# A change to a kernel

A Trainium2 kernel in Tile. Each change is traced through the code before it is run; then its result is given, and at the end why.

## The inputs

From the reference program:

~~~python
D_MODEL = 1024
BATCH = 1
SEQ = 512
DEPTH = 4
CTX_LEN = 256
GRID_W = 64
N_MIXERS = 3
N_CONV_LAYERS = (DEPTH + 2) // N_MIXERS
N_RWKV_LAYERS = (DEPTH + 1) // N_MIXERS
N_ATTN_LAYERS = DEPTH // N_MIXERS
CONV_WIDTH = 31
RWKV_HEAD = 64
RWKV_HEADS = D_MODEL // RWKV_HEAD
DECAY_LORA = 64
ICLR_LORA = 64
ATTN_HEAD = 128
ATTN_Q_HEADS = D_MODEL // 64
ATTN_KV_HEADS = ATTN_Q_HEADS // 2
ATTN_GROUP = ATTN_Q_HEADS // ATTN_KV_HEADS
ATTN_QW = ATTN_Q_HEADS * ATTN_HEAD
ATTN_KVW = ATTN_KV_HEADS * ATTN_HEAD
Q_BLOCK = 128
ROPE_THETA = 10000.0
AXIS_DIM = ATTN_HEAD // 2
NORM_EPS = 1e-6
LN_EPS = 1e-5
GN_EPS = 64e-5
kernel_name = "hybrid_conv_rwkv7_gqa_prefix_dit"
~~~

The reference program's inputs, by name, type and shape:

~~~text
x: float32 [1, 512, 1024]
c: float32 [1, 1024]
ctx: float32 [1, 256, 1024]
c_ctx: float32 [1024]
norm_g: float32 [4, 1024]
mod_w: float32 [4, 1024, 3072]
mod_b: float32 [4, 3072]
conv_w_in: float32 [2, 1024, 3072]
conv_dw: float32 [2, 31, 1024]
conv_db: float32 [2, 1024]
conv_ln_g: float32 [2, 1024]
conv_ln_b: float32 [2, 1024]
conv_w_out: float32 [2, 1024, 1024]
rwkv_mu: float32 [1, 6, 1024]
rwkv_w_r: float32 [1, 1024, 1024]
rwkv_w_k: float32 [1, 1024, 1024]
rwkv_w_v: float32 [1, 1024, 1024]
rwkv_w_g: float32 [1, 1024, 1024]
rwkv_w0: float32 [1, 2, 1024]
rwkv_w1: float32 [1, 2, 1024, 64]
rwkv_w2: float32 [1, 2, 64, 1024]
rwkv_a0: float32 [1, 2, 1024]
rwkv_a1: float32 [1, 2, 1024, 64]
rwkv_a2: float32 [1, 2, 64, 1024]
rwkv_k_k: float32 [1, 1024]
rwkv_k_a: float32 [1, 1024]
rwkv_r_k: float32 [1, 16, 64]
rwkv_ln_g: float32 [1, 1024]
rwkv_ln_b: float32 [1, 1024]
rwkv_w_o: float32 [1, 1024, 1024]
attn_w_in: float32 [1, 1024, 6144]
attn_q_g: float32 [1, 128]
attn_k_g: float32 [1, 128]
attn_w_out: float32 [1, 2048, 1024]
final_g: float32 [1024]
~~~

## The kernel

This version passes the check below. Parts that the changes do not touch are left out, as marked.

~~~python
from contextlib import ExitStack
import numpy as np
import concourse.bass as bass
import concourse.tile as tile
from concourse import mybir
F32 = mybir.dt.float32
F32R = mybir.dt.float32r
AF = mybir.ActivationFunctionType
ALU = mybir.AluOpType
AX = mybir.AxisListType
PSUM = bass.MemoryType.PSUM
DRAM = bass.MemoryType.DRAM
D = 1024
P = 128
NT = D // P
CTX = 256
SEQ = 512
TOK = CTX + SEQ
# ... lines 19 to 42 left out
class Trunk:
# ... lines 44 to 53 left out
    def vector_groups(self):
# ... lines 55 to 80 left out
        self.VT = self.cp.tile([P, r], F32, name="VT")
# ... lines 82 to 93 left out
            ps = self.ps_s.tile([P, 512], F32, tag="sm", name="vps")
# ... lines 95 to 108 left out
    def mm3(self, segs, w, x, kt, m0=0, m=P, k0=0, first=True, last=True):
        nc = self.nc
        (wh, wl), (xh, xl) = w, x
        for k in range(kt):
            for i, (a, b) in enumerate(((wh, xh), (wh, xl), (wl, xh))):
                for ps, ts in segs:
                    nc.tensor.matmul(ps, a[:, k, m0:m0 + m], b[k0 + k][:, ts],
                                     start=first and k == 0 and i == 0,
                                     stop=last and k == kt - 1 and i == 2)
    def modulation(self, i, w=512):
        nc = self.nc
        modT = self.modT[i]
        b = self.vbase[f"mod_b{i}"]
# ... lines 122 to 128 stand in the diff
                                  .rearrange("(k p) c -> p k c", p=P))
                for k in range(4):
                    nc.tensor.matmul(ps[32 * k:32 * k + 32, :w], self.sc[:, h * 4 + k, :], raw[:, k, :],
                                     start=h == 0, stop=h == 1)
# ... lines 133 to 139 stand in the diff
            nc.vector.tensor_tensor(out=modT[:, t, :], in0=pt[:, 0:2 * nq].rearrange("p (q t) -> p q t", t=2),
                                    in1=self.VT[:, b + t.start:b + t.stop].unsqueeze(2).to_broadcast([P, nq, 2]), op=ALU.add)
            if 2 * half <= n < 4 * half:
                h = slice(t.start - NT, t.stop - NT)
# ... lines 144 to 152 left out
        self.stat_ps = self.ps_b.tile([P, 1024], F32, tag="big", name="stat")
        self.stat_segs = [(0, CTX, SEQ)] if lat_only else [(0, CTX, SEQ), (512, 0, CTX)]
    def stat_add(self, m):
        nc = self.nc
        sq = self.scratch("sq")
        for o, t0, n in self.stat_segs:
# ... lines 159 to 161 left out
    def stat_end(self):
        nc = self.nc
        self.rpool = ExitStack()
        rp = self.rpool.enter_context(self.tc.tile_pool(name="rp", bufs=1, side="right"))
        self.R = R = rp.tile([P, TOK], F32, tag="R", name="R", bufs=1)
        for o, t0, n in self.stat_segs:
# ... lines 168 to 184 left out
    def conv_layer(self, i, j, lat_only, filler):
# ... lines 186 to 200 left out
        with tc.tile_pool(name="cv", bufs=1) as cv, tc.tile_pool(name="cd", bufs=1, space=DRAM) as cd:
# ... lines 202 to 207 left out
                ps = self.ps_b.tile([P, 1024], F32, tag="big", name="cps")
# ... lines 209 to 211 left out
            for m in range(NT):
                pb = project(1, m)
                pa = project(0, m)
# ... lines 215 to 237 left out
            for m in range(NT):
                pg = project(2, m)
                sg = cv.tile([P, TOK], F32, tag="sg", name="sg", bufs=2)
# ... lines 241 to 245 left out
            pm = self.ps_b.tile([P, 1024], F32, tag="big", name="pm")
            pq = self.ps_b.tile([P, 1024], F32, tag="big", name="pq")
            for m in range(NT):
                sq = self.tp.tile([P, 783], F32, tag="sq", name="sqy")
# ... lines 250 to 265 left out
            for m in range(NT):
                z = cv.tile([P, max(width, TOK)], F32, tag="yp", name="z", bufs=3)[:, :TOK]
                sg = cv.tile([P, TOK], F32, tag="sg", name="sg2", bufs=2)
# ... lines 269 to 280 left out
    def out_proj(self, i, w_out, y, segs):
# ... lines 282 to 284 left out
        for m in range(NT):
            w = self.wload(w_out[:, m * P:(m + 1) * P], NT, P, nc.gpsimd)
            ps = self.ps_b.tile([P, 1024], F32, tag="big", name="ops")
            self.mm3([(ps[:, 512 * s:512 * s + n], slice(t0, t0 + n)) for s, t0, n in segs], w, y, NT)
# ... lines 289 to 293 left out
                self.stat_add(m)
        if i < DEPTH - 1:
            self.stat_end()
# ... lines 297 to 303 stand in the diff
        self.dx = keep("dx")
        for m in range(NT):
            nc.sync.dma_start(self.dx[m][:, :CTX], self.xc[m])
            nc.sync.dma_start(self.dx[m][:, CTX:], self.xl[m])
        with tc.tile_pool(name="rk", bufs=1) as rk:
            self.T = [rk.tile([P, TOK], F32, name=f"T{d}", tag=f"T{d}") for d in range(2)]
            for d in range(2):
                z = slice(64, 128) if d == 0 else slice(0, 64)
# ... lines 312 to 316 left out
            for sl, h in ((0, slice(0, 64)), (1, slice(64, 128))):
# ... lines 318 to 320 left out
                nc.vector.tensor_scalar(out=self.MS[h, o + 1, :], in0=ka[h], scalar1=0.5, scalar2=None, op0=ALU.mult)
            self.KB = rk.tile([P, 2, NT], F32, name="KB")
            nc.vector.tensor_scalar(out=self.KB[:, 0, :], in0=ka, scalar1=-1.0, scalar2=2.0, op0=ALU.mult, op1=ALU.add)
# ... lines 324 to 334 stand in the diff
            nc.sync.dma_start(self.xc[m], self.dx[m][:, :CTX])
            nc.sync.dma_start(self.xl[m], self.dx[m][:, CTX:])
        with ExitStack() as c3:
            self.open_pools(c3)
            hp = c3.enter_context(tc.tile_pool(name="yp", bufs=1))
# ... lines 340 to 342 left out
            for k in range(NT):
                t = self.tp.tile([P, TOK + 1], F32, tag="gt", name="gt")
# ... lines 345 to 355 left out
            for m in range(NT):
                w = self.wload(I["rwkv_w_g"][0][:, m * P:(m + 1) * P], NT, P, nc.gpsimd)
                pg = self.ps_b.tile([P, 1024], F32, tag="big", name="pg")
# ... lines 359 to 363 left out
                bv = self.tp.tile([P, TOK], F32, tag="yb", name="yb")
                nc.sync.dma_start(bv, self.dbv[m])
                for o, t0, n in ((0, 0, CTX), (512, CTX, SEQ)):
                    pr = self.ps_s.tile([P, 512], F32, tag="sm", name="pr")
# ... lines 368 to 371 left out
                nc.gpsimd.tensor_tensor(out=y, in0=y, in1=bv, op=ALU.add)
                nc.vector.tensor_tensor(out=y, in0=y, in1=g, op=ALU.mult)
                nc.scalar.activation(yh[:, m, :], y, AF.Copy)
# ... lines 375 to 385 stand in the diff
        def norm(m):
            for z in (0, CTX + 1, W - 1):
                nc.gpsimd.memset(H[m][:, z:z + 1], 0.0)
            for s, o, t0, n in segs:
                hs = H[m][:, 1 + o:1 + o + n]
                nc.vector.scalar_tensor_tensor(out=hs, in0=self.xs(m, s), scalar=self.gs[i][:, m, s:s + 1],
                                               in1=self.R[:, t0:t0 + n], op0=ALU.mult, op1=ALU.mult)
                nc.scalar.activation(hs, hs, AF.Identity, bias=self.shift_c(i, m, s))
            t = self.tp.tile([P, 783], F32, tag="sq", name="nb")
            nc.gpsimd.tensor_tensor(out=t[:, :W - 2], in0=H[m][:, 0:W - 2], in1=H[m][:, 2:W], op=ALU.add)
            nc.vector.scalar_tensor_tensor(out=XX[m], in0=t[:, :W - 2], scalar=0.5, in1=H[m][:, 1:W - 1],
# ... lines 397 to 403 stand in the diff
                                           in1=H[k][:, 1:W - 1], op0=ALU.mult, op1=ALU.add)
        def plain(n, k, tag="mt"):
            t = self.tp.tile([P, 783], F32, tag=tag, name=tag, bufs=1 if tag == "mt" else 2)[:, :W - 2]
# ... lines 407 to 422 left out
        mk, mv, mr = (Mix(n) for n in (2, 3, 0))
# ... lines 424 to 429 left out
        fp = c1.enter_context(tc.tile_pool(name="f1", bufs=1))
        self.mark("L1lora")
        def project(w, x):
            ps = self.ps_b.tile([P, 1024], F32, tag="big", name="pps")
            self.mm3([(ps[:, 0:CTX], slice(0, CTX)), (ps[:, 512:1024], slice(CTX + 1, CTX + 1 + SEQ))], w, x, NT)
            return ps
        psegs = [(0, 0, CTX), (512, CTX, SEQ)]
        def evac(dst, ps, f):
            for o, t0, n in psegs:
                f(dst[:, t0:t0 + n], ps[:, o:o + n], t0, n)
        def lora(n, name, done):
# ... lines 441 to 447 stand in the diff
                    nc.tensor.matmul(ps[:, o:o + n_], wr[:, k, :], t[:, t0:t0 + n_], start=k == 0, stop=k == NT - 1)
                if k == NT - 1:
                    done(ps)
                if k % 2:
# ... lines 452 to 458 stand in the diff
                if m + 2 < NT:
# ... lines 460 to 468 stand in the diff
                    post(m - 1, prev)
                prev = st
            return lambda: post(NT - 1, prev)
        HA, HB = slice(0, 64), slice(64, 128)
        AL = fp.tile([P, TOK], F32, name="AL")
        def decay_done(ps):
# ... lines 475 to 477 left out
        def rate_done(ps):
            evac(AL, ps, lambda d, p, t0, n: nc.scalar.activation(d, p, AF.Copy))
        def gate_lerp():
# ... lines 481 to 488 stand in the diff
        def k_body(m, ps):
            k = self.tp.tile([P, TOK], F32, tag="t", name="k")
            evac(k, ps, lambda d, p, t0, n: nc.scalar.activation(d, p, AF.Copy))
            for n, h in ((1, HA), (0, HB)):
                nc.sync.dma_start(self.dF[m][h, n, :], k[h])
            kp = fp.tile([P, TOK], F32, tag="f0", name="kp", bufs=2)
            nc.gpsimd.tensor_scalar(out=kp, in0=k, scalar1=self.vec("k_k")[:, m:m + 1], scalar2=0.0, op0=ALU.mult, op1=ALU.add)
            sq = self.tp.tile([P, TOK], F32, tag="sq", name="ksq")
            nc.scalar.activation(sq, kp, AF.Square)
# ... lines 498 to 504 stand in the diff
                nc.scalar.activation(rn[:, t0:t0 + n], pn[:, o:o + n], AF.Sqrt, bias=self.eps_k)
            nc.vector.reciprocal(rn, rn)
# ... lines 507 to 531 stand in the diff
                    nc.tensor.matmul(pa[:, o:o + n], A2[w, m * P:(m + 1) * P], AL[w, t0:t0 + n], start=True, stop=True)
                    nc.scalar.activation(t[:, t0:t0 + n], pa[:, o:o + n], AF.Tanh, scale=0.5,
                                         bias=self.a0h[:, d * NT + m:d * NT + m + 1])
                nc.sync.dma_start(self.dF[m][:, 4 + d, :], t)
                ta.append(t)
            k = self.tp.tile([P, TOK], F32, tag="mt2", name="kl", bufs=1)
            for n, h in ((1, HA), (0, HB)):
                nc.sync.dma_start(k[h], self.dF[m][h, n, :])
            q = self.tp.tile([P, TOK], F32, tag="sq", name="q")
            nc.vector.scalar_tensor_tensor(out=q, in0=k, scalar=self.vec("r_k")[:, m:m + 1], in1=r, op0=ALU.mult, op1=ALU.mult)
            u = fp.tile([P, TOK], F32, tag="f2", name="u")
            nc.gpsimd.tensor_tensor(out=u, in0=ta[0], in1=ta[1], op=ALU.add)
            nc.vector.tensor_scalar(out=u, in0=u, scalar1=self.KB[:, 1, m:m + 1], scalar2=self.KB[:, 0, m:m + 1],
                                    op0=ALU.mult, op1=ALU.add)
# ... lines 546 to 603 stand in the diff
            Rw = RW[2 * d + p % 2]
            if h == 0:
                z = 64 if d == 0 else 0
                cc = slice(p * P, (p + 1) * P)
# ... lines 608 to 614 stand in the diff
            pz = sm("pz")
            for j in range(3):
# ... lines 617 to 623 stand in the diff
            yield
            pc = sm("pc")
# ... lines 626 to 636 stand in the diff
                yield
                share.tensor_tensor(out=F[:, sl, :], in0=F[:, sl, :], in1=M, op=ALU.mult)
# ... lines 639 to 658 stand in the diff
            G["R", h, d], G["DC", h, d], G["BK", h, d] = R, DC, BK
# ... lines 660 to 666 stand in the diff
                if u % 2 == 0:
                    pg[u] = sm("pg").rearrange("p (e c) -> p e c", c=2 * P)
                nc.tensor.matmul(pg[u - u % 2][:, u % 2, :], BK[:, u].rearrange("p s t -> p (s t)"), ARP[:, :, u, :], start=True, stop=True)
            def mask(u):
                nc.vector.tensor_tensor(out=GM[:, :, u:u + 2, :].rearrange("p g e c -> p e g c"),
# ... lines 672 to 683 left out
            mask(2)
            gram(4)
# ... lines 686 to 692 stand in the diff
                pt[u] = sm("pt").rearrange("p (e c) -> p e c", c=P)
                for e in range(3):
                    nc.tensor.transpose(pt[u][:, e, :], BK[:, u + e].rearrange("p s t -> p (s t)"), ident)
            mask(4)
            u0 = (h * 2 + d) * NQ
            for hd, rows in ((0, A), (1, B)):
                r0, g = hd * C, 2 * hd
                nc.sync.dma_start(G["gw"][hd][:, u0:u0 + NQ], GM[r0:r0 + 32, g])
                nc.sync.dma_start(G["gn"][hd][:, u0:u0 + NQ], GM[r0 + 32:r0 + C, g, :, 32:C])
                nc.sync.dma_start(GM[rows, g], G["A", h, d][rows])
            turn(0)
            yield
            nc.scalar.activation(BKT[:, 0:3, :], pt[0][:, 0:3], AF.Copy)
            turn(3)
            yield
# ... lines 708 to 721 stand in the diff
            yield
            for d in range(2):
                for w0, n in ((0, 4), (4, 3)):
                    pt = aux("pv").rearrange("p (e c) -> p e c", c=P)
                    for e in range(n):
                        w = w0 + e
                        nc.tensor.transpose(pt[:, e, :], V[:, w * C:(w + 2) * C], ident)
                    yield
                    na = min(n, NQ - w0)
                    nc.vector.tensor_copy(VT[B, d, w0:w0 + na, 0:C], pt[B, 0:na, 0:C])
                    b0 = 1 if w0 == 0 else 0
                    nc.scalar.activation(VT[A, d, w0 + b0 - 1:w0 + n - 1, C:2 * C], pt[A, b0:n, C:2 * C], AF.Copy)
                    if d == 0 and w0:
# ... lines 735 to 760 stand in the diff
                yield
                nc.vector.tensor_tensor(out=Ti[0:96, j + 1:32, 0:c], in0=Ti[0:96, j + 1:32, 0:c], in1=o, op=ALU.add)
                yield
            nc.vector.tensor_copy(inst[0:96], Ti[0:96].rearrange("p a b -> p b a"))
            td = ds.tile([4, 24, 32, 32], F32, tag="td", name="td")
# ... lines 766 to 772 stand in the diff
                    nc.sync.dma_start(TP[rows], td[hb].rearrange("u s t -> s u t"))
                c0 = (hb % 2) * 32
                nc.sync.dma_start(Tt[rows, :, c0:c0 + 32], ttd[hb].rearrange("u s t -> s u t"))
            G["TP"] = TP
            yield
        def inverse64(p, G):
            X = TP = G["TP"]
            Tt, LO = G["Tt"], G["LO"]
# ... lines 781 to 790 left out
            def keep(g):
                for r0 in (32, 96):
                    r = slice(r0, r0 + 32)
                    nc.vector.tensor_copy(X[r, g * 12:g * 12 + 12, :], px[g][r, 0:384].rearrange("p (u c) -> p u c", c=32))
            def right(g):
# ... lines 796 to 801 left out
            def store(g):
                for r0 in (0, 64):
                    r = slice(r0, r0 + 32)
                    nc.scalar.activation(Tt[r, g * 12:g * 12 + 12, 32:64], px[g][r, 0:384].rearrange("p (u c) -> p u c", c=32), AF.Copy)
            for g in range(2):
                yield from left(g)
                yield
                keep(g)
                yield
                yield from right(g)
                yield
                store(g)
# ... lines 814 to 828 stand in the diff
                if i:
# ... lines 830 to 839 stand in the diff
                tu = (h * 2 + d) * NQ + q
                for own in (A, B):
                    nc.tensor.matmul(pc[own, 1, :], Tt[own, tu, :], Z[own], start=True, stop=True)
                yield
                nc.scalar.activation(VT[A, d, q, 0:C], pc[A, 1, :], AF.Copy)
                nc.scalar.activation(VT[B, d, q, C:2 * C], pc[B, 1, :], AF.Copy)
                yield
                if i < 11:
                    for hd, own in ((0, A), (1, B)):
                        nc.tensor.matmul(pc[own, 2, :], BKT[:, q, hc(hd)], VT[:, d, q, hc(hd)], start=True, stop=True)
# ... lines 850 to 869 left out
        def centre(p, G):
            O = G["O"]
            n = CTX
            pm, sq = {}, {}
            os = [O[:, t * n:(t + 1) * n] for t in range(3)]
            def mean(t):
                pm[t] = aux("gm")
                nc.tensor.matmul(pm[t][:, :n], self.blk, os[t], start=True, stop=True)
# ... lines 878 to 884 stand in the diff
                nc.tensor.matmul(pm[t][0:2, :n], blk2, sq[t], start=True, stop=True)
            def keep(t):
                vr = sq[t][0:2]
                nc.scalar.activation(vr, pm[t][0:2, :n], AF.Copy, scale=1.0 / C)
                nc.sync.dma_start(self.dvar[2 * p:2 * p + 2, t * n:(t + 1) * n], vr)
            for unit in ((mean, 0), (take, 0), (mean, 1), (take, 1, square, 0), (), (var, 0), (keep, 0, square, 1), (mean, 2),
                         (take, 2), (var, 1), (keep, 1, square, 2), (), (var, 2), (keep, 2)):
# ... lines 892 to 896 left out
        def named(g, label):
            while True:
                self.mark(label)
                try:
                    v = next(g)
                except StopIteration:
                    return
                yield v
# ... lines 905 to 915 left out
        def stream():
            for n in range(-2, len(quarters)):
                for s in range(18):
                    for slots, g in ((GRAMS, gg[n:n + 1] if n >= 0 else []), (FEATS, fg[n + 1:n + 2]), (DECAYS, fg[n + 2:n + 3])):
                        if s in slots and g:
# ... lines 921 to 926 stand in the diff
        IB, IE = 7, 49
        def side(p):
            nxt = 0 <= p + 1 < NT
            G = GS[p + 1] if nxt else None
            early, late = {}, {}
            def run(g, slots, plan):
                for s in slots:
                    plan.setdefault(s, []).append(lambda g=g: next(g, None))
            if nxt:
# ... lines 936 to 945 left out
                run(i64, I64A, late)
            if 0 <= p < NT:
                run(GS[p]["i64"], I64B, late)
            if 1 <= p < NT:
                run(named(centre(p - 1, GS[p - 1]), f"centre{p - 1}"), CEN, late)
            for s in range(72):
                for plan in (early, late):
                    for f in plan.get(s, ()):
                        f()
# ... lines 955 to 962 stand in the diff
                for s in range(72 if p < NT else LAG):
                    c = chain.get(p if s >= LAG else p - 1)
                    if c:
                        next(c[s % 2])
                    next(Y)
                    if c:
                        next(c[s % 2])
                    next(X, None)
                    next(Y)
            for _ in named(centre(NT - 1, GS[NT - 1]), f"centre{NT - 1}"):
                pass
    def open_x(self):
        self.xpool = ExitStack()
        self.xcpool = ExitStack()
        xp = self.xpool.enter_context(self.tc.tile_pool(name="xp", bufs=1, side="right"))
        self.xl = [xp.tile([P, SEQ], F32, name=f"xl{m}", tag=f"xl{m}") for m in range(NT)]
        xc = self.xcpool.enter_context(self.tc.tile_pool(name="xcp", bufs=1, side="right"))
        self.xc = [xc.tile([P, CTX], F32, name=f"xc{m}", tag=f"xc{m}") for m in range(NT)]
    def xs(self, m, s):
        return self.xc[m] if s else self.xl[m]
    def open_pools(self, c):
        self.ps_b = c.enter_context(self.tc.tile_pool(name="ps_b", bufs=3, space=PSUM))
        self.ps_s = c.enter_context(self.tc.tile_pool(name="ps_s", bufs=2, space=PSUM))
        self.wp = c.enter_context(self.tc.tile_pool(name="wp", bufs=3))
# ... lines 987 to 992 stand in the diff
        for m in range(NT):
            self.nc.sync.dma_start(self.dumps[name][m * P:(m + 1) * P, :], self.xs(m, s))
    def build(self, ctx):
        nc, tc, I = self.nc, self.tc, self.I
        self.cp = cp = ctx.enter_context(tc.tile_pool(name="const", bufs=1))
        C = cp.tile([P, C_END], F32, name="C")
# ... lines 999 to 1010 left out
        self.sc = self.scpool.enter_context(tc.tile_pool(name="scp", bufs=1, side="right")).tile([P, NT, 32], F32, name="sc")
# ... lines 1012 to 1015 left out
        with ExitStack() as c0:
# ... lines 1017 to 1023 left out
            with tc.tile_pool(name="vr", bufs=8) as self.vp, tc.tile_pool(name="xin", bufs=3) as xin:
# ... lines 1025 to 1031 left out
                rp = self.rpool.enter_context(tc.tile_pool(name="rp", bufs=1, side="right"))
                self.R = rp.tile([P, TOK], F32, tag="R", name="R", bufs=1)
                st = xin.tile([P, TOK // P], F32, name="st", tag="st", bufs=1)
                rps = self.ps_b.tile([P, 1024], F32, tag="big", name="rps")
                for t in range(TOK // P):
# ... lines 1037 to 1042 left out
                        ps = self.ps_s.tile([P, 512], F32, tag="sm", name="xps")
# ... lines 1044 to 1049 left out
                    sq = xin.tile([P, D], F32, name="sq", bufs=1)
# ... lines 1051 to 1065 left out
            def fill():
# ... lines 1067 to 1075 left out
        with tc.tile_pool(name="dr", bufs=1, space=DRAM) as dr:
# ... lines 1077 to 1093 left out
    def final(self, c3):
        nc, tc = self.nc, self.tc
        self.mark("final")
        fp = c3.enter_context(tc.tile_pool(name="fp", bufs=2))
# ... lines 1098 to 1100 left out
            ps = self.ps_b.tile([P, D], F32, tag="big", name="fps")
# ... lines 1102 to 1110 left out
    def attn_layer(self, i):
        nc, tc, I = self.nc, self.tc, self.I
        HD, QW, KVW = 128, 2048, 1024
        SCALE = HD ** -0.5
        w_in, w_out = I["attn_w_in"][0], I["attn_w_out"][0]
        with ExitStack() as c:
            self.ps_b = c.enter_context(tc.tile_pool(name="aps_b", bufs=2, space=PSUM))
            sm = c.enter_context(tc.tile_pool(name="aps_s", bufs=1, space=PSUM))
# ... lines 1119 to 1123 left out
            wp = c.enter_context(tc.tile_pool(name="awp", bufs=3))
            self.wp, self.raw_bufs = wp, 1
            pp = c.enter_context(tc.tile_pool(name="app", bufs=4))
            self.scratch = lambda tag: pp.tile([P, TOK], F32, tag="P", name=tag)
            PJ = lambda name: sm.tile([P, 512], F32, tag="pj", name=name, bufs=2)
# ... lines 1129 to 1132 left out
            ahead = {("k", 0): halves(QW)}
# ... lines 1134 to 1195 left out
            def turned(raw, tiles, hd, hi, lo):
                pt = PJ("kt").rearrange("p (e c) -> p e c", c=P)
# ... lines 1198 to 1201 left out
            def keys(g):
# ... lines 1203 to 1206 left out
                ws = ahead.pop(("k", g), None) or halves(QW + g * 256)
# ... lines 1208 to 1221 left out
            def values(g):
                self.mark(f"L2v{g}")
                ws = halves(QW + KVW + g * 256)
# ... lines 1225 to 1230 left out
            def queries(g, kv):
# ... lines 1232 to 1235 left out
                ws = halves(g * 512 + kv * 256)
# ... lines 1237 to 1260 left out
            def out(g):
                if g == 3:
                    self.stat_begin(True)
                OG = [st8["O", 4 * g + n] for n in range(4)]
# ... lines 1265 to 1276 left out
            def scores(N, pair):
# ... lines 1278 to 1280 left out
                for qt in (2 * pair, 2 * pair + 1):
                    qs = slice(qt * P, (qt + 1) * P)
                    ps = self.ps_b.tile([P, 1024], F32, tag="big", name="sps")
# ... lines 1284 to 1286 left out
                    st = ap.tile([P, 4], F32, tag="st", name="st", bufs=4)
# ... lines 1288 to 1294 left out
            def attend(N, pair):
# ... lines 1296 to 1298 left out
                if pair == 0:
                    st8["O", N] = tuple(ap.tile([P, SEQ], F32R, tag=f"OG{e}{N % 4}", name="OG") for e in range(2))
                po = sm.tile([P, 256], F32, tag="po", name="po", bufs=1)
                for k2 in range(3):
                    pt = sm.tile([P, 4, P], F32, tag="pt", name="ptp", bufs=1)
# ... lines 1304 to 1306 left out
                            nc.tensor.transpose(pt[:, 2 * e + q, :], st8["P", N, 2 * pair + q][:, kt * P:(kt + 1) * P], self.ident)
# ... lines 1308 to 1316 left out
                nc.vector.scalar_tensor_tensor(out=og, in0=po, scalar=0.5, in1=st8["G", N][:, cc], op0=ALU.mult, op1=ALU.mult)
# ... lines 1318 to 1375 left out
~~~

## The check

Each version is built for the chip and then run in the instruction-level simulator with its race detector on. The run must end, and the outputs must be finite and agree with the reference within bounds. A version can fail by a data race, a semaphore race, a deadlock, NaN or inf, wrong values, a read of memory that it has not written, or a refusal by the build. The simulator fills memory that was never written with NaN and refuses most reads of bytes that still belong to an earlier tile. Tile gives a tile its slot at its first write; tiles of one tag take their slots in the order in which the code first writes them, while other ready work may be reordered; a deadlock over slots is found when the kernel is built.

## Change 1, to the kernel above

~~~diff
--- before.py
+++ after.py
@@ -122,7 +122,7 @@
         half, nq = D // 2 // w, w // P
         order = [x * 2 * half + y for h in range(2) for x in (0, 1) for y in range(h * half, h * half + half)]
         for n in order + list(range(4 * half, 6 * half)):
-            ps = self.ps_s.tile([P, 512], F32, tag="sm", name="mps")
+            ps, pt = self.mod_ps()
             for h in range(2):
                 raw = self.mp.tile([P, 4, w], F32, tag="mraw", name="mraw", bufs=self.mbufs)
                 nc.sync.dma_start(raw, self.I["mod_w"][i][h * 512:(h + 1) * 512, n * w:(n + 1) * w]
@@ -133,7 +133,7 @@
                 yield
             row = self.mp.tile([P, w], F32, tag="mrow", name="mrow")
             nc.scalar.activation(row, ps[:, :w], AF.Copy)
-            pt = self.ps_s.tile([P, 512], F32, tag="sm", name="mpt")
+            pt = pt()
             for q in range(nq):
                 nc.tensor.matmul(pt[:, 2 * q:2 * q + 2], row[:, q * P:(q + 1) * P], self.pick, start=True, stop=True)
             t = slice(nq * n, nq * n + nq)
@@ -297,7 +297,7 @@
     def rwkv_layer(self, i, dr):
         nc, tc, I = self.nc, self.tc, self.I
         keep = lambda n: [dr.tile([P, TOK], F32, name=f"{n}{m}", tag=f"{n}{m}") for m in range(NT)]
-        self.dv, self.dbv, self.dy = (keep(n) for n in ("dv", "dbv", "dy"))
+        self.dv, self.db, self.dbv, self.dy = (keep(n) for n in ("dv", "db", "dbv", "dy"))
         self.dgx = [dr.tile([P, TOK + 1], F32, name=f"dgx{m}", tag=f"dgx{m}") for m in range(NT)]
         self.dF = [dr.tile([P, 6, TOK], F32, name=f"dF{m}", tag=f"dF{m}") for m in range(NT)]
         self.dvar = dr.tile([2 * NT, TOK], F32, name="dvar", tag="dvar")
@@ -324,11 +324,15 @@
             nc.vector.tensor_scalar(out=self.KB[:, 1, :], in0=ka, scalar1=0.5, scalar2=None, op0=ALU.mult)
             self.a0h = rk.tile([P, 2 * NT], F32, name="a0h")
             nc.vector.tensor_scalar(out=self.a0h, in0=self.vec("a0", 2), scalar1=0.5, scalar2=None, op0=ALU.mult)
+            cv = ExitStack()
+            self.ps_b = cv.enter_context(tc.tile_pool(name="ps_v", bufs=2, space=PSUM))
+            self.wp = cv.enter_context(tc.tile_pool(name="wpv", bufs=3))
+            self.vt = cv.enter_context(tc.tile_pool(name="vt", bufs=1))
+            self.raw_bufs = 2
             with ExitStack() as c1:
-                self.open_pools(c1)
-                self.rwkv_features(i, c1)
+                vproj = self.rwkv_features(i, c1, cv)
             with ExitStack() as c2:
-                self.rwkv_scan(c2)
+                self.rwkv_scan(c2, cv, vproj)
         self.mark("L1y")
         self.open_x()
         for m in range(NT):
@@ -375,11 +379,19 @@
                 nc.vector.tensor_tensor(out=yl[:, m, :], in0=y, in1=yh.bitcast(F32)[:, m, :], op=ALU.subtract)
             self.out_proj(i, I["rwkv_w_o"][0], ([yh[:, m, :] for m in range(NT)], [yl[:, m, :] for m in range(NT)]),
                           self.segs_of(False))
-    def rwkv_features(self, i, c1):
+    def rwkv_features(self, i, c1, cv):
         nc, tc, I = self.nc, self.tc, self.I
+        W, MB = TOK + 3, 8
+        xp = cv.enter_context(tc.tile_pool(name="x1", bufs=MB))
+        self.tp = c1.enter_context(tc.tile_pool(name="tp1", bufs=2))
+        ps_x = c1.enter_context(tc.tile_pool(name="ps_x", bufs=1, space=PSUM, side="right"))
+        both = lambda tag, name: ps_x.tile([P, 1024], F32, tag=tag, name=name)
+        def mod_ps():
+            t = both("fill", "mps")
+            return t[:, 0:512], lambda: t[:, 512:1024]
+        self.mod_ps = mod_ps
         hp = c1.enter_context(tc.tile_pool(name="h1", bufs=1))
         self.mark("L1norm")
-        W, MB = TOK + 3, 9
         H = [hp.tile([P, W], F32, name=f"H{m}", tag=f"H{m}") for m in range(NT)]
         XX = [hp.tile([P, W - 2], F32, name=f"XX{m}", tag=f"XX{m}") for m in range(NT)]
         segs = [(0, CTX + 1, CTX, SEQ), (1, 0, 0, CTX)]
@@ -397,7 +409,6 @@
                                            op0=ALU.mult, op1=ALU.subtract)
         self.mp, self.mbufs = c1.enter_context(tc.tile_pool(name="mp1", bufs=1)), 1
         mod3 = self.modulation(DEPTH - 1, 256)
-        xp = c1.enter_context(tc.tile_pool(name="x1", bufs=MB))
         mu = self.vec("mu", 6)
         def lerp(t, n, k):
             nc.vector.scalar_tensor_tensor(out=t, in0=XX[k], scalar=mu[:, n * NT + k:n * NT + k + 1],
@@ -441,7 +452,7 @@
             wr = fp.tile([P, NT, P], F32, tag="lw", name="lraw")
             for d in range(2):
                 nc.sync.dma_start(wr[:, :, 64 * d:64 * d + 64], I[name][0][d].rearrange("(k p) c -> p k c", p=P))
-            ps = self.ps_b.tile([P, 1024], F32, tag="big", name="lps")
+            ps = both("fill", "lps")
             for k in range(NT):
                 t = plain(n, k)
                 for o, t0, n_ in ((0, 0, CTX), (512, CTX + 1, SEQ)):
@@ -452,7 +463,7 @@
                     yield
         def wcol(name, m):
             return self.wload(I[name][0][:, m * P:(m + 1) * P], NT, P, nc.vector)
-        def phase(label, name, x, nxt, body, post, ahead):
+        def phase(label, name, x, nxt, body, post, ahead, pulls):
             self.mark(label)
             for m in range(NT):
                 w = ahead.pop(0)
@@ -460,9 +471,8 @@
                     ahead.append(wcol(name, m + 2))
                 ps = project(w, (x.h, x.l))
                 st = body(m, ps)
-                for f in fillers[:1]:
-                    if next(f, f) is f:
-                        fillers.pop(0)
+                for _ in range(pulls):
+                    next(fill, None)
                 if nxt is not None:
                     nxt.step()
                 if m:
@@ -481,8 +491,12 @@
             for k in range(NT):
                 nc.sync.dma_start(self.dgx[k], plain(5, k))
                 yield
-        fillers = [lora(1, "rwkv_w1", decay_done), lora(4, "rwkv_a1", rate_done),
-                   mod3, gate_lerp()]
+        def filler():
+            yield from lora(1, "rwkv_w1", decay_done)
+            yield from lora(4, "rwkv_a1", rate_done)
+            yield from mod3
+            yield from gate_lerp()
+        fill = filler()
         ahead = [wcol("rwkv_w_k", 0), wcol("rwkv_w_k", 1)]
         A2 = fp.tile([P, D], F32, name="A2")
         nc.sync.dma_start(A2, I["rwkv_a2"][0].rearrange("d l c -> (d l) c"))
@@ -498,7 +512,7 @@
             return kp, sq
         def k_post(m, st):
             kp, sq = st
-            pn = self.ps_b.tile([P, 1024], F32, tag="big", name="pn")
+            pn = both("post", "pn")
             rn = fp.tile([P, TOK], F32, tag="f1", name="rn")
             for o, t0, n in psegs:
                 nc.tensor.matmul(pn[:, o:o + n], self.blk, sq[:, t0:t0 + n], start=True, stop=True)
@@ -507,25 +521,17 @@
             nc.gpsimd.tensor_tensor(out=kp, in0=kp, in1=rn, op=ALU.mult)
             for n, h in ((0, HA), (1, HB), (2, slice(0, P))):
                 nc.sync.dma_start(self.dF[m][h, n, :], kp[h])
-        last = phase("L1k", "rwkv_w_k", mk, mv, k_body, k_post, ahead)
-        ahead = [wcol("rwkv_w_v", 0), wcol("rwkv_w_v", 1)]
-        def v_body(m, ps):
-            v = self.tp.tile([P, TOK], F32, tag="t", name="v")
-            evac(v, ps, lambda d, p, t0, n: nc.scalar.activation(d, p, AF.Copy))
-            nc.sync.dma_start(self.dv[m], v)
+        last = phase("L1k", "rwkv_w_k", mk, mr, k_body, k_post, ahead, 1)
+        ahead = [wcol("rwkv_w_r", 0), wcol("rwkv_w_r", 1)]
+        def r_body(m, ps):
             if m == 0:
                 last()
-        def none(m, st):
-            pass
-        phase("L1v", "rwkv_w_v", mv, mr, v_body, none, ahead)
-        ahead = [wcol("rwkv_w_r", 0), wcol("rwkv_w_r", 1)]
-        def r_body(m, ps):
             r = self.tp.tile([P, TOK], F32, tag="t", name="r")
             evac(r, ps, lambda d, p, t0, n: nc.scalar.activation(d, p, AF.Copy))
             nc.sync.dma_start(self.dF[m][:, 3, :], r)
             ta = []
             for d in range(2):
-                pa = self.ps_b.tile([P, 1024], F32, tag="big", name="pa")
+                pa = both("post", "pa")
                 w = slice(64 * d, 64 * d + 64)
                 t = fp.tile([P, TOK], F32, tag=f"f{d}", name=f"ta{d}", bufs=2 - d)
                 for o, t0, n in psegs:
@@ -546,58 +552,92 @@
             nc.vector.tensor_tensor(out=q, in0=q, in1=u, op=ALU.mult)
             return q
         def r_post(m, q):
-            pb = self.ps_b.tile([P, 1024], F32, tag="big", name="pb")
-            v = self.tp.tile([P, TOK], F32, tag="mt2", name="vl", bufs=1)
-            nc.sync.dma_start(v, self.dv[m])
-            bv = fp.tile([P, TOK], F32, tag="f3", name="bv")
+            pb = both("post", "pb")
+            b = fp.tile([P, TOK], F32, tag="f3", name="b")
             for o, t0, n in psegs:
                 nc.tensor.matmul(pb[:, o:o + n], self.blk, q[:, t0:t0 + n], start=True, stop=True)
-                nc.vector.tensor_tensor(out=bv[:, t0:t0 + n], in0=pb[:, o:o + n], in1=v[:, t0:t0 + n], op=ALU.mult)
-            nc.sync.dma_start(self.dbv[m], bv)
-        last2 = phase("L1r", "rwkv_w_r", mr, None, r_body, r_post, ahead)
+                nc.scalar.activation(b[:, t0:t0 + n], pb[:, o:o + n], AF.Copy)
+            nc.sync.dma_start(self.db[m], b)
+        last2 = phase("L1r", "rwkv_w_r", mr, mv, r_body, r_post, ahead, 6)
+        ws = [wcol("rwkv_w_v", 0), wcol("rwkv_w_v", 1)]
+        def v_tile(m):
+            w = ws.pop(0)
+            ps = self.ps_b.tile([P, 1024], F32, tag="big", name="vps")
+            for k in range(NT):
+                self.mm3([(ps[:, 0:CTX], slice(0, CTX)), (ps[:, 512:1024], slice(CTX + 1, CTX + 1 + SEQ))], [a[:, k:k + 1] for a in w],
+                         ([mv.h[k]], [mv.l[k]]), 1, first=k == 0, last=k == NT - 1)
+                if k == 0 and m + 2 < NT:
+                    ws.append(wcol("rwkv_w_v", m + 2))
+                if k < NT - 1:
+                    yield
+            b = self.vt.tile([P, TOK], F32, tag="b", name="b")
+            nc.sync.dma_start(b, self.db[m])
+            v = self.vt.tile([P, TOK], F32, tag="v", name="v")
+            evac(v, ps, lambda d, p, t0, n: nc.scalar.activation(d, p, AF.Copy))
+            nc.sync.dma_start(self.dv[m], v)
+            nc.gpsimd.tensor_tensor(out=b, in0=b, in1=v, op=ALU.mult)
+            nc.sync.dma_start(self.dbv[m], b)
+            yield
+        def v_rest():
+            for m in range(1, NT):
+                yield from v_tile(m)
+        first = v_tile(0)
+        for _ in range(NT - 1):
+            next(first)
         last2()
-        for f in fillers:
-            for _ in f:
-                pass
+        for _ in first:
+            pass
+        for _ in fill:
+            pass
         self.scpool.close()
-    def rwkv_scan(self, c2):
+        return v_rest()
+    def rwkv_scan(self, c2, cv, vproj):
         nc, tc = self.nc, self.tc
         C = 64
         HF = 384
         NQ = 6
         EH = -float(np.exp(-0.5))
-        tr = c2.enter_context(tc.tile_pool(name="tr", bufs=1))
-        sc = c2.enter_context(tc.tile_pool(name="scn", bufs=2))
+        NE = 4
         ds = c2.enter_context(tc.tile_pool(name="dsc", bufs=2, space=DRAM))
-        ps = c2.enter_context(tc.tile_pool(name="pscan", bufs=1, space=PSUM))
+        early = c2.enter_context(tc.tile_pool(name="scn", bufs=1, side="right"))
+        pearly = c2.enter_context(tc.tile_pool(name="pscan", bufs=1, space=PSUM, side="right"))
+        late = {}
+        def open_late():
+            cv.close()
+            late["s"] = c2.enter_context(tc.tile_pool(name="scl", bufs=1))
+            late["p"] = c2.enter_context(tc.tile_pool(name="psl", bufs=1, space=PSUM))
+            late["V"] = V = late["s"].tile([P, HF + 2 * C], F32, name="V", tag="V")
+            nc.gpsimd.memset(V[:, 0:C], 0.0)
+            nc.gpsimd.memset(V[:, C + HF:], 0.0)
+        def ring(tag, n, bufs):
+            r = n % bufs
+            shape = {"GM": [P, 4, NQ, C], "BKT": [P, NQ, P], "R": [P, NQ, C], "Tt": [P, 24, C]}[tag]
+            return (early if r < (1 if tag == "Tt" else NE + (tag == "R")) else late["s"]).tile(shape, F32, tag=f"{tag}{r}", name=tag)
         ident = self.ident
         A, B = slice(0, 64), slice(64, 128)
         self.mark("L1scan")
-        RW = [sc.tile([P, P], F32, name=f"RW{d}{e}", tag=f"RW{d}{e}", bufs=1) for d in range(2) for e in range(2)]
+        RW = [early.tile([P, P], F32, name=f"RW{d}{e}", tag=f"RW{d}{e}", bufs=1) for d in range(2) for e in range(2)]
         for d in range(2):
             z = slice(64, 128) if d == 0 else slice(0, 64)
             for e in range(2):
                 nc.gpsimd.memset(RW[2 * d + e][z], 0.0)
-        ARP = sc.tile([P, 4, NQ, C], F32, name="ARP", tag="ARP", bufs=1)
+        ARP = early.tile([P, 4, NQ, C], F32, name="ARP", tag="ARP", bufs=1)
         nc.gpsimd.memset(ARP[A, 2:4], 0.0)
         nc.gpsimd.memset(ARP[B, 0:2], 0.0)
-        V = sc.tile([P, HF + 2 * C], F32, name="V", tag="V", bufs=1)
-        nc.gpsimd.memset(V[:, 0:C], 0.0)
-        nc.gpsimd.memset(V[:, C + HF:], 0.0)
-        blk2 = sc.tile([P, 2], F32, name="blk2", tag="blk2", bufs=1)
+        blk2 = early.tile([P, 2], F32, name="blk2", tag="blk2", bufs=1)
         nc.vector.tensor_copy(blk2, self.blk[:, ::C])
         def pieces(h, d):
             if d == 0:
                 return [(0, h * HF, HF)]
             return [(0, CTX + HF, HF - CTX), (HF - CTX, 0, CTX)] if h == 0 else [(0, CTX, HF)]
         def sm(name, tag="sm", bufs=3):
-            return ps.tile([P, 512], F32, tag=tag, name=name, bufs=bufs)
+            return pearly.tile([P, 512], F32, tag=tag, name=name, bufs=bufs)
         def aux(name):
             return sm(name, "aux", 1)
         ch = lambda a: a.rearrange("p (q t) -> p q t", t=C)
         def feats(p, h, d, G):
             share = nc.vector if 4 * p + 2 * h + d < NSH else nc.gpsimd
-            F = tr.tile([P, 3, HF], F32, tag="F", name="F", bufs=2)
+            F = early.tile([P, 3, HF], F32, tag="F", name="F", bufs=2)
             for o, t0, w in pieces(h, d):
                 nc.sync.dma_start(F[:, 0:2, o:o + w], self.dF[p][:, 0:2, t0:t0 + w])
                 nc.sync.dma_start(F[:, 2, o:o + w], self.dF[p][:, 4 + d, t0:t0 + w])
@@ -608,7 +648,7 @@
                 nc.sync.dma_start(Rw[z:z + 1], self.I["rwkv_w0"][0][d:d + 1, cc])
                 nc.sync.dma_start(Rw[64 * d:64 * d + 64], self.I["rwkv_w2"][0][d][:, cc])
             yield
-            KR = tr.tile([P, 2, HF], F32, tag="KR", name="KR")
+            KR = early.tile([P, 2, HF], F32, tag="KR", name="KR")
             for o, t0, w in pieces(h, d):
                 nc.sync.dma_start(KR[:, :, o:o + w], self.dF[p][:, 2:4, t0:t0 + w])
             fv = [(x if d == 0 else x[:, ::-1]) for x in (F[:, 0, :], F[:, 1, :], KR[:, 0, :], KR[:, 1, :])]
@@ -617,7 +657,7 @@
                 nc.tensor.matmul(pz[:, j * P:(j + 1) * P], self.T[d][:, h * HF + j * P:h * HF + (j + 1) * P], Rw,
                                  start=True, stop=True)
             yield
-            sg = tr.tile([P, HF], F32, tag="sg", name="sg")
+            sg = early.tile([P, HF], F32, tag="sg", name="sg")
             nc.scalar.activation(sg, pz[:, :HF], AF.Tanh, scale=0.5)
             yield
             nc.vector.tensor_scalar(out=sg, in0=sg, scalar1=0.5, scalar2=0.5, op0=ALU.mult, op1=ALU.add)
@@ -626,11 +666,11 @@
             for j in range(3):
                 nc.tensor.matmul(pc[:, j * P:(j + 1) * P], sg[:, j * P:(j + 1) * P], self.tri, start=True, stop=True)
             yield
-            Dt = tr.tile([P, NQ, C + 1], F32, tag="Dt", name="Dt")
+            Dt = early.tile([P, NQ, C + 1], F32, tag="Dt", name="Dt")
             nc.gpsimd.memset(Dt[:, :, 0:1], 1.0)
             nc.scalar.activation(Dt[:, :, 1:], ch(pc[:, :HF]), AF.Exp, scale=EH)
             yield
-            iD = tr.tile([P, HF], F32, tag="iD", name="iD")
+            iD = early.tile([P, HF], F32, tag="iD", name="iD")
             for sl, M in ((0, iD), (1, F[:, 2, :])):
                 nc.gpsimd.tensor_scalar(out=M, in0=F[:, 2, :], scalar1=self.MS[:, 2 * sl + 1, p:p + 1],
                                         scalar2=self.MS[:, 2 * sl, p:p + 1], op0=ALU.mult, op1=ALU.add)
@@ -639,20 +679,20 @@
                 yield
                 if sl == 0:
                     nc.scalar.activation(iD, pc[:, :HF], AF.Exp, scale=-EH)
-                    DC = sc.tile([P, NQ], F32, tag="DC", name="DC", bufs=12)
+                    DC = early.tile([P, NQ], F32, tag="DC", name="DC", bufs=12)
                     nc.vector.tensor_copy(DC.unsqueeze(2), Dt[:, :, C:])
                     yield
-            G["A", h, d] = Ah = sc.tile([P, NQ, C], F32, tag="A", name="A", bufs=2)
+            G["A", h, d] = Ah = early.tile([P, NQ, C], F32, tag="A", name="A", bufs=2)
             nc.gpsimd.tensor_tensor(out=Ah, in0=ch(fv[2]), in1=Dt[:, :, 0:C], op=ALU.mult)
             yield
-            R = sc.tile([P, NQ, C], F32, tag="R", name="R", bufs=11)
+            R = ring("R", 4 * p + 2 * h + d, 11)
             nc.gpsimd.tensor_tensor(out=R, in0=ch(fv[3]), in1=Dt[:, :, 1:], op=ALU.mult)
             yield
             for x, src in ((0, Ah), (1, R)):
                 for hd, rows in ((0, A), (1, B)):
                     nc.scalar.activation(ARP[rows, 2 * hd + x], src[rows], AF.Copy)
                 yield
-            BK = tr.tile([P, NQ, 2, C], F32, tag="BK", name="BK")
+            BK = early.tile([P, NQ, 2, C], F32, tag="BK", name="BK")
             share.tensor_tensor(out=BK[:, :, 0, :], in0=ch(fv[0]), in1=ch(iD), op=ALU.mult)
             yield
             share.tensor_tensor(out=BK[:, :, 1, :], in0=ch(fv[1]), in1=ch(iD), op=ALU.mult)
@@ -660,7 +700,7 @@
             yield
         def grams(p, h, d, G):
             BK = G["BK", h, d]
-            GM = sc.tile([P, 4, NQ, C], F32, tag="GM", name="GM", bufs=10)
+            GM = ring("GM", 4 * p + 2 * h + d, 10)
             G["GM", h, d] = GM
             pg = {}
             def gram(u):
@@ -686,7 +726,7 @@
             yield
             gram(5)
             yield
-            BKT = sc.tile([P, NQ, P], F32, tag="BKT", name="BKT", bufs=10)
+            BKT = ring("BKT", 4 * p + 2 * h + d, 10)
             G["BKT", h, d] = BKT
             pt = {}
             def turn(u):
@@ -708,14 +748,14 @@
             nc.scalar.activation(BKT[:, 3:6, :], pt[3][:, 0:3], AF.Copy)
             yield
         def values(p, h, G):
-            VT = sc.tile([P, 2, NQ, P], F32, tag="VT", name="VT", bufs=3)
+            VT = late["s"].tile([P, 2, NQ, P], F32, tag="VT", name="VT", bufs=3)
             G["VT", h] = VT
-            pend = None
+            V = late["V"]
             for d in range(2):
                 if d == 0:
-                    dst = V[:, C:C + HF]
+                    dst = late["V"][:, C:C + HF]
                 else:
-                    Vr = tr.tile([P, HF], F32, tag="Vr", name="Vr")
+                    Vr = late["s"].tile([P, HF], F32, tag="Vr", name="Vr")
                     dst = Vr
                 for o, t0, w in pieces(h, d):
                     nc.sync.dma_start(dst[:, o:o + w], self.dv[p][:, t0:t0 + w])
@@ -735,26 +775,26 @@
                         nc.scalar.activation(V[:, C:C + HF], Vr[:, ::-1], AF.Copy)
                     yield
         def load_inverse(G):
-            G["inst"] = inst = tr.tile([P, 32, 32], F32, tag="inst", name="inst")
+            G["inst"] = inst = early.tile([P, 32, 32], F32, tag="inst", name="inst")
             for hd in range(2):
                 nc.sync.dma_start(inst[hd * 48:hd * 48 + 24], G["gw"][hd][:, :, 0:32].rearrange("s u t -> u s t"))
                 nc.sync.dma_start(inst[hd * 48 + 24:hd * 48 + 48], G["gn"][hd].rearrange("s u t -> u s t"))
         def inverse(p, G):
             inst = G["inst"]
-            G["LO"] = LO = tr.tile([P, 24, 32], F32, tag="LO", name="LO")
+            G["LO"] = LO = early.tile([P, 24, 32], F32, tag="LO", name="LO")
             for hd in range(2):
                 nc.sync.dma_start(LO[hd * C:hd * C + 32], G["gw"][hd][:, :, 32:C])
-            Ti = tr.tile([P, 32, 32], F32, tag="Ti", name="Ti")
+            Ti = early.tile([P, 32, 32], F32, tag="Ti", name="Ti")
             nc.gpsimd.memset(Ti[0:96], 0.0)
             nc.gpsimd.memset(Ti[0:96].rearrange("p a b -> p (a b)")[:, ::33], 1.0)
-            Tt = sc.tile([P, 24, C], F32, tag="Tt", name="Tt")
+            Tt = ring("Tt", p, 2)
             G["Tt"] = Tt
             for hb in (1, 3):
                 nc.gpsimd.memset(Tt[hb * 32:(hb + 1) * 32, :, 0:32], 0.0)
             yield
             for j in range(31):
                 n, c = 31 - j, j + 1
-                tm = tr.tile([P, 256], F32, tag="tm", name="tm")
+                tm = early.tile([P, 256], F32, tag="tm", name="tm")
                 o = tm[0:96, 0:n * c].rearrange("p (a b) -> p a b", b=c)
                 nc.vector.tensor_tensor(out=o, in0=inst[0:96, j, j + 1:32].unsqueeze(2).to_broadcast([96, n, c]),
                                         in1=Ti[0:96, j, 0:c].unsqueeze(1).to_broadcast([96, n, c]), op=ALU.mult)
@@ -766,7 +806,7 @@
             ttd = ds.tile([4, 24, 32, 32], F32, tag="ttd", name="ttd")
             nc.sync.dma_start(td.rearrange("a u s t -> (a u) s t"), Ti[0:96])
             nc.sync.dma_start(ttd.rearrange("a u s t -> (a u) s t"), inst[0:96])
-            TP = tr.tile([P, 24, 32], F32, tag="TP", name="TP")
+            TP = early.tile([P, 24, 32], F32, tag="TP", name="TP")
             for hb in range(4):
                 rows = slice(hb * 32, (hb + 1) * 32)
                 if hb % 2 == 0:
@@ -814,15 +854,15 @@
                 yield
         def scan(p, d, G):
             if d == 0:
-                G["O"] = sc.tile([P, TOK], F32, tag="O", name="O")
+                G["O"] = late["s"].tile([P, TOK], F32, tag="O", name="O", bufs=2)
             O, Tt = G["O"], G["Tt"]
             for i in range(12):
                 h, q = divmod(i, NQ)
                 VT, GM, R, BKT = (G["VT", h], *(G[n, h, d] for n in ("GM", "R", "BKT")))
                 dc = G["DC", h, d][:, q:q + 1]
                 hc = lambda hd: slice(hd * C, (hd + 1) * C)
-                pc = ps.tile([P, 3, C], F32, tag=f"c{d}", name=f"c{d}")
-                pO = ps.tile([P, C], F32, tag=f"o{d}", name=f"o{d}")
+                pc = late["p"].tile([P, 3, C], F32, tag=f"c{d}", name=f"c{d}")
+                pO = late["p"].tile([P, C], F32, tag=f"o{d}", name=f"o{d}")
                 for hd, own, oth in ((0, A, B), (1, B, A)):
                     rows = oth if i == 0 else slice(0, P)
                     nc.tensor.matmul(pc[own, 0, :], GM[rows, 2 * hd, q, :], VT[rows, d, q, hc(hd)], start=True, stop=True)
@@ -830,10 +870,10 @@
                     for hd, own in ((0, A), (1, B)):
                         nc.tensor.matmul(pO[own, :], VT[own, d, q, hc(hd)], R[own, q, :], start=True, stop=False)
                 yield
-                Z = sc.tile([P, C], F32, tag=f"Z{d}", name="Z", bufs=1)
+                Z = late["s"].tile([P, C], F32, tag=f"Z{d}", name="Z", bufs=1)
                 nc.scalar.activation(Z, pc[:, 0, :], AF.Copy)
                 if 0 < i < 11:
-                    SD = sc.tile([P, C], F32, tag=f"SD{d}", name="SD", bufs=1)
+                    SD = late["s"].tile([P, C], F32, tag=f"SD{d}", name="SD", bufs=1)
                     nc.scalar.activation(SD[A], VT[A, d, q, 0:C], AF.Copy, scale=dc[A])
                     nc.gpsimd.tensor_scalar(out=SD[B], in0=VT[B, d, q, C:2 * C], scalar1=dc[B], scalar2=0.0, op0=ALU.mult, op1=ALU.add)
                 yield
@@ -878,7 +918,7 @@
             def take(t):
                 nc.vector.scalar_tensor_tensor(out=os[t], in0=pm[t][:, :n], scalar=-1.0 / C, in1=os[t], op0=ALU.mult, op1=ALU.add)
             def square(t):
-                sq[t] = tr.tile([P, n], F32, tag="osq", name="osq")
+                sq[t] = late["s"].tile([P, n], F32, tag="osq", name="osq")
                 nc.scalar.activation(sq[t], os[t], AF.Square)
             def var(t):
                 pm[t] = aux("gv")
@@ -921,6 +961,7 @@
                             next(g[0])
                     yield
         LAG = 4
+        VSPAN = 6 * 18
         I64A, I64B = [63, 64, 66, 68, 69, 71], [2, 3, 5, 7, 8, 10]
         VAL0, VAL1 = [33, 36, 37, 39, 40, 42, 43, 45, 46], [47, 50, 51, 53, 54, 56, 57, 59, 60]
         CEN = [12, 13, 15, 16, 18, 19, 21, 22, 24, 25, 27, 28, 30, 31, 33, 34]
@@ -955,8 +996,12 @@
                     yield
         with tc.manual_schedule(engines={nc.tensor.engine, nc.vector.engine, nc.scalar.engine, nc.gpsimd.engine}):
             X = stream()
-            for _ in range(6 * 18):
+            vp = named(vproj, "L1v")
+            for n in range(VSPAN):
+                for _ in range((n + 1) * 56 // VSPAN - n * 56 // VSPAN):
+                    next(vp)
                 next(X)
+            open_late()
             chain = {p: [named(scan(p, d, GS[p]), f"scan{p}") for d in range(2)] for p in range(NT)}
             for p in range(-1, NT + 1):
                 Y = side(p)
@@ -987,6 +1032,8 @@
         self.tp = c.enter_context(self.tc.tile_pool(name="tp", bufs=2))
         self.raw_bufs = 2
         self.scratch = lambda tag: self.tp.tile([P, TOK], F32, tag=tag, name=tag)
+        half = lambda: self.ps_s.tile([P, 512], F32, tag="sm", name="mps")
+        self.mod_ps = lambda: (half(), half)
     def dump_x(self, name, s):
         if name not in self.dumps:
             return
~~~

### Trace

1. Hunks in the diff's order.
 - `modulation`: `ps` and `pt` come from `self.mod_ps()`; `pt` is now a callable called later.
 - `rwkv_layer`: new DRAM list `self.db`; new stack `cv` with PSUM `ps_v` (2 bufs), SBUF `wpv` (3), `vt` (1); `open_pools(c1)` goes.
 - `rwkv_features`: `x1` moves to `cv`, MB 9 to 8; `tp1`; right-side PSUM `ps_x` with tags `fill` and `post`.
 - `lora`, `pn`, `pa`, `pb` move to `both(...)`.
 - `phase` gains `pulls`; the fillers become one generator; phase order becomes k, r, then v by `v_tile`.
 - `r_post` writes `db`; `v_tile` forms `dbv = db * v`.
 - `rwkv_scan`: pools `early` and `pearly` on the right, `open_late` closing `cv` and opening `scl` and `psl`; `ring` splits the GM, BKT, R, Tt slots.
 - the drive loop interleaves `vproj` with the first 108 steps of the stream.
 - `open_pools` sets `mod_ps` for the other layers.

2. Modulation. With `open_pools`, `mod_ps` returns `(half(), half)`: the first tile `sm`, the second made at `pt = pt()`, as before. In the RWKV layer, `t` is [P, 1024] F32, 4 KiB or two banks; `ps` is bank 0 and `pt` bank 1. `ps` matmuls write rows 32k to 32k+31 with `start=h == 0`; `pt` starts in the other bank, so no bits are cleared across. `w` is 256, so `ps[:, :w]` stays within 512 columns. Other `modulation` users might lack `mod_ps`; the drained fill and `open_pools` usage show that the attribute persists once set, but a late use with a closed `ps_x` would need an unseen caller. `mod3` is `DEPTH - 1`, the final modulation, and is drained at the latest by `for _ in fill`. The initial modulation stands in build around `c0`, whose pool opening is left out.

3. PSUM in features. `ps_v`: 2 × 2 banks = 4. `ps_x`: `fill` and `post`, each 1 × 2 banks = 4. Total 8 of 8. Does anything else in features take `ps_s`? `norm`, `lerp` and `plain` use none; `project` uses `ps_b` tag `big`. Line group 424 to 429 is left out, but the former `ps_s` was only used by modulation in the printed code of features.

4. PSUM in the scan. `pearly` has `sm` 3 + `aux` 1 = 4 banks on the right, after `ps_x` closes with `c1`. `ps_v` keeps 4 on the left until `open_late`. Then `psl` has `c0`, `c1`, `o0`, `o1` = 4. Total 8 each time.

5. Pool stack order. Left: `rk`, then `wpv`, `vt` from `cv`, then `x1`, then `tp1`, `h1`, `mp1`, `f1` from `c1`. `c1` closes first, leaving `cv` on top on the left. In `c2`, `ds` is DRAM, `early` and `pearly` are right. `open_late` closes `cv` while the left top is `x1`: last in, first out holds. `cv` itself has no `with`, but it closes in `open_late`, before `rk`. Right: does another right pool lie above or below? `scp` is right and closes by `self.scpool.close()` at the end of features. `ps_x` is PSUM on the right, another memory. `R`'s pool `rp` was opened by an earlier `stat_end`, and is presumably closed in lines 424 to 429, left out; the order is unchanged by the diff. At `early`'s opening `scp` is shut. `c2` closes `psl`, `scl`, `pearly`, `early`, `ds` in reverse order; `self.open_x()` follows.

6. MB = 8. What does a Mix hold? Lines 407 to 422 are left out, but `MB` was 9 for 8 tiles of one mix plus one of lookahead. With `bufs=MB` of 8, can `nxt.step()` write the next mix's tile while the current mix is still read? In `phase`, `nxt.step()` is called after `project(w, (x.h, x.l))` for m, and m+1 through 7 still read all of `x.h[k]`. If one tag ringed over 8 slots, the next mix's tile 0 would need x tile 0's slot, whose release depends on later projects. The engine streams: PE at project m+1 reads old tile 0; the new tile 0 waits for it. Ordering by Tile needs all reads of the old tile to be emitted before its release; releases depend on all accessors, so the new write waits for project 7. Does anything before project 7 wait on the new write? Vector work after `nxt.step()`, namely `post(m-1)` and `wcol` splitting, could sit behind it if order were strict, but the page text says other ready work may be reordered. What `step` does on each call is unseen: it may take one tile's raw lerp into `mt` and split into h and l only at a later time. The old code had one spare among 9, which cannot hold 8 lookahead tiles either; so at m=1 the old ninth-plus-one tile would wait in the same way. The wait mechanism at 8 is therefore the one at 9, met one step sooner.

7. Does that wait close a cycle now? In phase k, at m=0 `mr` tile 0 waits for project 7 of k. `t` buffers in `step` may be held, and a filler's `plain` uses tag `mt` with `bufs=1`. If `step` took `mt` for a lerp, released by the h and l writes, the lora's `plain(n, k)` would take `mt` after it. The lora is not needed by project 7 of k: projects need `ahead` weights through `wload` and `ps_b` slots freed by `k_body`'s ACT evacuation into `t` of `tp1`. `k` in `t` frees after its DMAs and `kp`; `kp` (2 bufs) frees after `k_post`, which needs `pn`, `rn`, `sq`. None needs `mt`, unless `post` tags meet: `post` slot is held by `pn` only. So no cycle by these tags in phase k. In phase r: `kl` uses `mt2`, `q` uses `sq`, `u` uses `f2`, and AL is needed by `pa`.

8. AL is the next question. In phase r, `pa` reads `AL`, written by `rate_done` at the end of the second lora. `phase("L1k", ..., 1)` pulls 8 times. `lora` yields at odd k: 4 yields each, `done(ps)` before the yield at k=7. So pulls 1 to 4 finish the first lora, 5 to 8 the second, with `done` in pull 8 at m=7 of k. AL is thus written in code before `r_body(0)`. Any extra yield at lines in `lora` is not seen; the old list advanced on a StopIteration pull too, so `yield from` is no slower. T, written by `decay_done`, is read only in the scan.
 `last()` moves to the head of `r_body(0)`, after the r projection; `kp` and `sq` of k m=7 are still live: `sq` has 2 bufs and its next `q` comes after `last()`.

9. `plain` and mix recipes: `plain` reads `XX[k]` and `H[k]`, in `h1`, open until `c1` closes; the fill is drained before the return, at the latest by `for _ in fill`. `mv` is stepped during phase r 8 times, so all its tiles are written before `v_tile(0)`, and it lives in `x1` (in `cv`).

10. `v_tile(0)`: `[a[:, k:k + 1] for a in w]` gives [P, 1, P]; `mm3` with kt=1 reads `a[:, 0, 0:128]`, `b[0][:, ts]`. `start=first and k == 0 and i == 0` is true only for tile k=0; `stop` at k=7. Two segments lie in different banks of `ps`, so each is its own group. `ws` pops 0, and appends 2 at k=0: three `wpv` buffers suffice. Yields: 7 inside plus one at the end, 8. The `first` generator takes 7 nexts, then `last2()` writes `db[7]`, then the rest reads `db[0]`, written by `r_post(0)`. For the scan, 7 tiles × 8 = 56 yields, and the loop makes exactly `108*56//108` = 56 nexts. After the 56th `next`, m=7 has emitted its `dbv` store: the generator is suspended after it, with all instructions issued. `named` passes each value.

11. `wcol` inside `v_tile` calls `wload` with `self.wp` = `wpv` and `self.raw_bufs`=2; `wload` (left out) may also use `self.tp`? Its known arguments are the weight slice, `NT`, `P`, engine. It used `open_pools`' `wp` before. In scan `tp1` is closed; if `wload` drew from `tp`, it would fail, but `raw_bufs` is set beside `wp` in attention too, where `self.wp, self.raw_bufs = wp, 1` is set with no `tp`. So the raw tile comes from `wp`.

12. Does `manual_schedule` make order strict? Inside it PE, DVE, ACT and Pool follow code order. `v_tile` order: at k=0, `wcol(m+2)` issues a DMA and ACT and Vector split. Its slot in `wpv` is that of m-1 (3 bufs), whose matmuls precede. Raw has 2 bufs, freed by earlier splits. `ps` has 2 bufs, freed by evac earlier. `b` (1 buf) waits for the m-1 `dbv` store; `v` likewise for store and multiply. All are earlier in order, so no cycle.

13. `late` in the first 108 steps: do the gg and fg paths touch `late["s"]`? Stream n runs from -2; 108 steps cover n=-2..3. `gg[n]` for n=0..3 and `fg` up to index 5. Rings: GM r = 0..3 < NE=4, early. BKT the same. R for 0..5 at most; r < 5 is early, r=5 would be `late["s"]`, a KeyError before `open_late`. Feats for index n+1 runs in FEATS and n+2 in DECAYS: at n=3, `fg[4]` in FEATS and `fg[5]` in DECAYS. R is created after `pc`, exponents and DC, near the tail of feats. DECAYS is the head of the generator (F load, pz, tanh), so R of index 5 falls in FEATS at n=4. R of index 4 is r=4, early by `NE + (tag == "R")`. The `NE + 1` count matches exactly this. Tt p=0 is early, p=1 late; inverses run in `side(-1)` for p=0, after `open_late`.

14. Ring tags and slots: a ring slot is a one-buffer tag `GM{r}`. GM 10 slots, index 10 reuses r=0: same rotation as `bufs=10`. Index 9 is late, all opened. DC remains 12.

15. Values: `V = late["V"]` is read inside `values`, which runs in `side`, after `open_late`. V's memsets precede. `late["s"]` sits on the space of `x1`, `wpv`, `vt`; a slot write into the freed bytes waits for old readers through Tile's releases. `dst = late["V"]` is the same tile. The memset on Pool in `open_late` waits for the last `v_tile` work, all issued earlier; the DMA store of `b` and `v` needs nothing later.

16. `dv[p]` is read by `values(0)` in `side(-1)`; `dv[0]` was written in features, `dv[7]` before `open_late`. `dbv[m]` is read later in `L1y`. DRAM tiles are tracked. `Vr`, `osq`, `Z`, `SD`, `O` (bufs=2) keep old counts (`sc` default 2, `tr` default 1).

17. Space: early per partition: GM 4×4×6×64×4 = 24 KiB; BKT 4×3 = 12 KiB; R 5×1.5 = 7.5; Tt 6; RW 2; ARP 6; F 9; KR 3; sg, iD 3; Dt 1.5; A 3; BK 3; inst, Ti 8; LO, TP 6; tm 1; about 95 KiB. During overlap `cv` adds x1: if h and l, 8×2×769×4 = 48 KiB; wpv about 24 plus raw 8; vt 6; about 86. With `rk` (T 6 and more) and constants the total cannot be formed. Late: GM 36, BKT 18, R 9, Tt 6, VT 9, V, Vr 3.5, O 6, near 88, alike; the total equals the old pools. Nothing printed exceeds.

18. New operands: Pool multiplies `b` by `v`, both SBUF; ACT evacuates `pb` from PSUM; no Pool operand in PSUM. Arithmetic of `b*v` is the same product as before.

19. Weighing: no fault is met in the printed lines. The riskiest new access is R of index 5 against the missing late pool, closed by FEATS lagging DECAYS; next are the 8-slot mixes, whose step is unseen, and the space total. Forecast: a pass.

Verdict before the run: it passes the check (chance of passing: 77 in 100).

### Result

The version passed the check.

## Why change 1 passed

A near version read memory that it had not written, or went out of bounds:

~~~text
RuntimeError: Attempt to read data for sbuf tensor AL_3540 (id: 409) accessed memory that's uninitialized
~~~

From that version to this one:

~~~diff
--- before.py
+++ after.py
@@ -464,5 +464,5 @@
         def wcol(name, m):
             return self.wload(I[name][0][:, m * P:(m + 1) * P], NT, P, nc.vector)
-        def phase(label, name, x, nxt, body, post, ahead):
+        def phase(label, name, x, nxt, body, post, ahead, pulls):
             self.mark(label)
             for m in range(NT):
@@ -472,7 +472,6 @@
                 ps = project(w, (x.h, x.l))
                 st = body(m, ps)
-                for f in fillers[:1]:
-                    if next(f, f) is f:
-                        fillers.pop(0)
+                for _ in range(pulls):
+                    next(fill, None)
                 if nxt is not None:
                     nxt.step()
@@ -493,6 +492,10 @@
                 nc.sync.dma_start(self.dgx[k], plain(5, k))
                 yield
-        fillers = [lora(1, "rwkv_w1", decay_done), lora(4, "rwkv_a1", rate_done),
-                   mod3, gate_lerp()]
+        def filler():
+            yield from lora(1, "rwkv_w1", decay_done)
+            yield from lora(4, "rwkv_a1", rate_done)
+            yield from mod3
+            yield from gate_lerp()
+        fill = filler()
         ahead = [wcol("rwkv_w_k", 0), wcol("rwkv_w_k", 1)]
         A2 = fp.tile([P, D], F32, name="A2")
@@ -519,5 +522,5 @@
             for n, h in ((0, HA), (1, HB), (2, slice(0, P))):
                 nc.sync.dma_start(self.dF[m][h, n, :], kp[h])
-        last = phase("L1k", "rwkv_w_k", mk, mr, k_body, k_post, ahead)
+        last = phase("L1k", "rwkv_w_k", mk, mr, k_body, k_post, ahead, 1)
         ahead = [wcol("rwkv_w_r", 0), wcol("rwkv_w_r", 1)]
         def r_body(m, ps):
@@ -556,5 +559,5 @@
                 nc.scalar.activation(b[:, t0:t0 + n], pb[:, o:o + n], AF.Copy)
             nc.sync.dma_start(self.db[m], b)
-        last2 = phase("L1r", "rwkv_w_r", mr, mv, r_body, r_post, ahead)
+        last2 = phase("L1r", "rwkv_w_r", mr, mv, r_body, r_post, ahead, 6)
         ws = [wcol("rwkv_w_v", 0), wcol("rwkv_w_v", 1)]
         def v_tile(m):
@@ -585,7 +588,6 @@
         for _ in first:
             pass
-        for f in fillers:
-            for _ in f:
-                pass
+        for _ in fill:
+            pass
         self.scpool.close()
         return v_rest()
~~~

The easiest place to break is `AL`. `rate_done` writes it at the end of the second `lora`, and `r_body(0)` reads it in the `pa` matmuls. In the kernel before the change the v phase stood between k and r, so its pulls protected that read. Now r follows k directly, and k gives only 8 pulls, each after `body`.

`lora` yields at k = 1, 3, 5, 7, and calls `done(ps)` before the last yield. With `yield from lora(1, ...)` then `yield from lora(4, ...)`, pull 5 runs straight into the second generator. Pulls 5 to 8 make its four pairs, and pull 8, at k's m = 7, calls `rate_done`. `AL` is written in code order before `r_body(0)`.

In the near version `if next(f, f) is f:` spent pull 5 on finding the first generator exhausted and popping it. Pulls 6 to 8 reached k = 5 of the second `lora`; `rate_done` needed pull 9, which came only after `r_body(0)`. The message names `AL_3540` as uninitialized; the reader is likely the `pa` matmul. The deciding rules are the code's pull count and the checker's refusal of unwritten bytes.

On a chip. No chip run of this version is shown, and a pass in the simulator leaves that open.

The trace in hindsight. The forecast was right. Step 8 decided it by counting 8 pulls.

Step 8 is false in "the old list advanced on a StopIteration pull too": that pull only popped the list and did no filler work, which is the pull the near version lacked.

Step 17 is false in "VT 9": 3 × 2 × 6 × 128 × 4 bytes is 18 KiB. The listed late items then sum to 96.5 KiB, not "near 88"; `Z`, `SD` and `osq` add 2 KiB more.

Steps 6 and 9 rested on the unseen `Mix`, step 11 on the unseen `wload`, step 13 on the unseen slot lists and quarter order, and step 5 on the unseen closing of `rp`. The pass settles for the checker that space, slots and `late["s"]` hold.

To carry over. When a phase between a producer run by generator pulls and its reader is removed, count the pulls to the producer's last write, including any pull spent only on finding a generator exhausted.
